# A change to a kernel

A Trainium2 kernel in raw Bass for eight cores. Each change is traced through the code before it is run; then its result is given, and at the end why.

## The inputs

From the reference program:

~~~python
D_MODEL = 2048
BATCH = 4
SEQ = 2048
DEPTH = 1
DEC_BATCH = 128
DEC_SEQ = 8
CHUNK = 128
A_WIDTH = 1024
A_GROUPS = 4
A_GROUP_DIM = A_WIDTH // A_GROUPS
B_WIDTH = 1024
CONV_W = 3
N_MEM = 256
X_HEADS = 4
X_HEAD_DIM = D_MODEL // X_HEADS
D_FF = 4 * D_MODEL
EPS = 1e-6
IN_WIDTHS = (A_WIDTH, A_WIDTH, B_WIDTH, B_WIDTH, B_WIDTH, D_MODEL, D_MODEL)
IN_WIDTH = sum(IN_WIDTHS)
IN_SPLITS = tuple(int(s) for s in np.cumsum(IN_WIDTHS)[:-1])
def setup_inputs(seed: int = 0) -> dict:
    key = jax.random.key(seed)
    ks = jax.random.split(key, 32)
    f32 = jnp.float32
    def nrm(k, shape, scale=1.0):
        return jax.random.normal(k, shape, f32) * scale
    def gain(k, shape):
        return 1.0 + 0.1 * jax.random.normal(k, shape, f32)
    return {
        "x_prompt": nrm(ks[0], (BATCH, SEQ, D_MODEL)),
        "x_sample": nrm(ks[1], (DEC_BATCH, DEC_SEQ, D_MODEL)),
        "state_conv": nrm(ks[2], (DEPTH, DEC_BATCH, CONV_W - 1, B_WIDTH)),
        "cache_mem_k": nrm(ks[3], (DEPTH, DEC_BATCH, N_MEM, X_HEADS, X_HEAD_DIM)),
        "cache_mem_v": nrm(ks[4], (DEPTH, DEC_BATCH, N_MEM, X_HEADS, X_HEAD_DIM)),
        "mem_prompt": nrm(ks[5], (BATCH, N_MEM, D_MODEL)),
        "norm_mix_g": gain(ks[6], (DEPTH, D_MODEL)),
        "w_in": nrm(ks[7], (DEPTH, D_MODEL, IN_WIDTH), D_MODEL ** -0.5),
        "ln_v_g": gain(ks[8], (DEPTH, A_WIDTH)),
        "ln_v_b": nrm(ks[9], (DEPTH, A_WIDTH), 0.02),
        "w_spatial": nrm(ks[10], (DEPTH, A_GROUPS, CHUNK, CHUNK), CHUNK ** -0.5),
        "b_spatial": gain(ks[11], (DEPTH, A_GROUPS, CHUNK)),
        "conv_w": nrm(ks[12], (DEPTH, CONV_W, B_WIDTH), CONV_W ** -0.5),
        "w_branch_a": nrm(ks[13], (DEPTH, A_WIDTH, D_MODEL), A_WIDTH ** -0.5),
        "w_branch_b": nrm(ks[14], (DEPTH, B_WIDTH, D_MODEL), B_WIDTH ** -0.5),
        "w_mix_out": nrm(ks[15], (DEPTH, D_MODEL, D_MODEL), D_MODEL ** -0.5),
        "norm_x_g": gain(ks[16], (DEPTH, D_MODEL)),
        "norm_mem_g": gain(ks[17], (DEPTH, D_MODEL)),
        "w_q": nrm(ks[18], (DEPTH, D_MODEL, D_MODEL), D_MODEL ** -0.5),
        "w_k": nrm(ks[19], (DEPTH, D_MODEL, D_MODEL), D_MODEL ** -0.5),
        "w_v": nrm(ks[20], (DEPTH, D_MODEL, D_MODEL), D_MODEL ** -0.5),
        "w_x_out": nrm(ks[21], (DEPTH, D_MODEL, D_MODEL), D_MODEL ** -0.5),
        "norm_mlp_g": gain(ks[22], (DEPTH, D_MODEL)),
        "w_up": nrm(ks[23], (DEPTH, D_MODEL, D_FF), D_MODEL ** -0.5),
        "w_down": nrm(ks[24], (DEPTH, D_FF, D_MODEL), D_FF ** -0.5),
        "norm_final_g": gain(ks[25], (D_MODEL,)),
    }
~~~

## The kernel

This version passes the check below. Parts that the changes do not touch are left out, as marked.

~~~python
import numpy as np
from contextlib import ExitStack
import concourse.bass as bass
import concourse.mybir as mybir
from concourse.bass_utils import run_bass_kernel_spmd
F32 = mybir.dt.float32
BF16 = mybir.dt.bfloat16
AF = mybir.ActivationFunctionType
ALU = mybir.AluOpType
AX = mybir.AxisListType
NCORES = 8
P = 128
D = 2048
KC = 16
NPR = 1024
NSM = 128
TO = NPR + NSM
TX = TO + 2
NT = 3
NW = TO // NT
AW = 1024
EPS = 1e-6
OFF_U, OFF_V, OFF_B, OFF_C, OFF_XIN, OFF_GA, OFF_GB = 0, 1024, 2048, 3072, 4096, 5120, 7168
SCALE = 512 ** -0.5
NB = 3
NKV = 11
SLAB = 4096
BLK = 1024
TH = TO // 2
TQ = TH // 2
PRODS = (2, 5, 1, 4, 3, 7, 6)
V_AFTER = {"cx1": 0, "bu0": 1, "bu1": 2, "bu2": 3, "bu3": 4, "bu4": 5, "bu5": 6, "bu6": 7}
CXBU = ["cx0", "cx1"] + [n for c in range(6) for n in ("bu%d" % c, "cx%d" % (c + 2))] + ["bu6", "bu7"]
def pe_order():
    o = [("x", k) for k in range(KC)]
    for s in range(3):
        for ti in range(9):
            if s or ti >= 7:
                o.append(("v", s, ti))
            if (s, ti) == (1, 3):
                o += [("rb", 0, 0), ("rb", 0, 1)]
            if (s, ti) == (1, 5):
                o.append(("rb", 0, 2))
            if s == 2 and ti < 4:
                o.append(("ms", ti))
            if (s, ti) == (2, 7):
# ... lines 47 to 56 left out
    for k in range(KC):
        o.append(("mix", k))
        if k:
            o.append(("st", 1, k - 1))
    o += [("qs",), ("st", 1, 15), ("qse",)]
    for c in range(4):
        o.append(("q", 0, c))
        o += [("k", 0, b) for b in range((0, 7, 10, 13)[c], (7, 10, 13, 16)[c])]
    o += [("sp", 0, p) for p in range(4)]
    for h in range(1, 4):
        n_vv = (0, 2, 2, 2, 2, 2, 3, 3) if h > 1 else (0, 0, 0, 4, 3, 3, 3, 3)
        o.append(("ss", h - 1))
        for i in range(8):
            o.append(("q" if i % 2 else "qa", h, i // 2))
            if i == 0:
                o.append(("ts", h - 1))
            if h == 1 and i in (1, 2):
                o.append(("tp", 0, i - 1))
            o += [("vv", h - 1, b) for b in range(sum(n_vv[:i]), sum(n_vv[:i + 1]))]
        o += [("pv", h - 1, 0), ("pv", h - 1, 1), ("sp", h, 0), ("pv", h - 1, 2), ("pv", h - 1, 3)]
        for k in range(KC):
            o += [("xo", h - 1, k), ("k", h, k)]
            if k in (3, 6, 9):
                o.append(("sp", h, k // 3))
            if k in (13, 15):
                o.append(("tp", h, (k - 13) // 2))
    o += [("ss", 3)] + [("pv", 3, c) for c in range(4)]
    for k in range(KC):
        o.append(("xp", k))
        if k == 0:
            o.append(("ts", 3))
        if k >= 2:
            o.append(("st", 2, k - 2))
        if k >= 1:
            o.append(("vv", 3, k - 1))
    o.append(("vv", 3, 15))
    o += [("xs", 0), ("xs", 1), ("st", 2, 14), ("st", 2, 15), ("sts", 2), ("up", 0, 0), ("rb", 2, 0), ("rb", 2, 1),
          ("rb", 2, 2), ("up", 0, 1)]
    o += [("up", 0, j) for j in range(2, KC)]
    for fg in range(4):
        if fg:
            o += [("up", fg, j) for j in range(KC)]
        for m in range(8):
            for i in PRODS:
                if i == 6 and fg == 3 and m:
                    o.append(("st3", m - 1))
                o.append(("dm", fg, m, i))
    o += [("st3", 7)] + [("rbf", t) for t in range(NT)]
    return o
def act_order():
    o = [("sq", 0, k) for k in range(KC)] + [("rs", 0)]
    for s in range(3):
        for ti in range(9):
            o += [("vc", s, ti), ("vs", s, ti)]
            if (s, ti) == (1, 3):
                o += [("rbc", 0, 0), ("rbc", 0, 1)]
            if (s, ti) == (1, 5):
                o.append(("rbc", 0, 2))
            if (s, ti) in ((1, 5), (1, 7), (2, 1), (2, 3)):
                o.append(("msq", {(1, 5): 0, (1, 7): 1, (2, 1): 2, (2, 3): 3}[s, ti]))
            if (s, ti) == (2, 4):
                o.append(("mrs",))
    o += [("mbc",), ("lnsq",)] + [("vn", ti) for ti in range(9)]
    for c in range(8):
        o += [(n, c) for n in ("cs", "t0", "t0s", "pl", "pss")]
        if c:
            o += [("Vb", c - 1, 0), ("Vo", c - 1), ("Vb", c - 1, 1)]
    o += [("Vb", 7, 0), ("Vo", 7), ("Vb", 7, 1)]
# ... lines 125 to 127 left out
    for k in range(KC):
        o += [("sq", 1, k), ("xn", 1, k)]
    o.append(("rs", 1))
    o += [("stc", 0)] + [("ex", 0, t) for t in range(8)]
# ... lines 132 to 138 left out
    for k in range(KC):
        o.append(("sq", 2, k))
        if k % 2:
            o.append(("xn", 2, k))
    o += [("osc", 3), ("sqs", 2), ("rs", 2)] + [("rbc", 2, t) for t in range(3)]
    for fg in range(4):
# ... lines 145 to 147 left out
def dve_order():
# ... lines 149 to 152 left out
    def tiles(*ts):
        return [(n, t) for t in ts for n in (("lg", "lb") if t < 8 else ("lg", "lf", "lb"))]
    def cx(c):
        return [("t1", c), ("t1h", c)], [(n, c) for n in ("p01", "p2", "ps", "ph", "a1", "a1s", "a2", "a2s", "cr")]
# ... lines 157 to 198 left out
    for fg in range(4):
        for c in range(8):
            if c == 7:
                o += [("wp", fg, 0), ("w1", fg, 0)]
            o.append(("ur", fg, 2 * c))
            if c:
                o += [(n, fg, c - 1) for n in ("h1", "h2", "h3", "h4")]
            o.append(("ur", fg, 2 * c + 1))
        o.append(("d2", fg, 0))
        o += [(n, fg, 7) for n in ("h1", "h2", "h3", "h4")]
        for m in range(8):
# ... lines 210 to 213 left out
            o += [("d7", fg, m), ("d6", fg, m)]
            if fg == 3 and m:
                o.append(("ss", m - 1))
    o += [("ss", 7), ("rc", 3)] + [("dgt", t) for t in range(NT)] + [("yt", t) for t in range(NT)]
    o += [("y", k) for k in range(1, KC)]
    return o
def slab_order():
# ... lines 221 to 235 left out
    for h in range(1, 4):
        o += [(("q", h, i), "w_q", 2 * h + i, ("q", h, 2 * i + 1)) for i in range(2)]
        o += [(("xo", h - 1, i), "w_xo", 2 * (h - 1) + i, ("xo", h - 1, 8 * i + 7)) for i in range(2)]
    o += [(("xo", 3, i), "w_xo", 6 + i, ("xs", 1)) for i in range(2)]
    for fg in range(4):
        o += [(("up", fg, i), "w_up", 8 * fg + i, ("up", fg, 2 * i + 1)) for i in range(8)]
        o += [(("down", fg, i), "w_down", 8 * fg + i, ("dm", fg, i, 6)) for i in range(8)]
    return o
def set_units():
    o = []
    for u in pe_order():
        n = u[0]
        if n == "C":
            o.append((u, "dve", ("t1h", u[1])))
        elif n == "I":
            o.append((u, "dve", ("ph", u[1])))
        elif n == "B":
            o.append((u, "dve", ("yb", u[1])))
        elif n == "U":
            o.append((u, "dve", ("ya", u[1])))
        elif n in ("GA", "GB"):
            o.append((u, "dve", ("g", u[1], 0 if n == "GA" else 1)))
        elif n in ("BA", "BB"):
            o.append((u, "dve", ("ma" if n == "BA" else "mc", u[1])))
        elif n == "mix":
            o.append((u, "dve", ("r1", u[1])))
        elif n == "qa" or (n == "q" and u[1] == 0):
            o.append((("q", u[1], u[2]), "dve", ("q", u[1], u[2])))
        elif n == "sp" and u[1] == 0 and u[2] != 2:
            o.append((u, "act", ("ex", 0, 2 * u[2] + 1)))
        elif n == "pv":
            o.append((u, "dve" if u[2] % 2 else "act", ("pvc", u[1], u[2])))
        elif n == "xo" or n == "xp":
            o.append((u, "dve", u))
        elif n == "xs":
            o.append((u, "dve", ("xsa", u[1])))
        elif n == "up":
            o.append((u, "dve", ("ur", u[1], u[2])))
    return o
def build_program():
    nc = bass.Bass("TRN2", target_bir_lowering=False, dynamic_dma_scratch_size=8192)
    def din(name, shape):
        return nc.dram_tensor(name, list(shape), F32, kind="ExternalInput").ap()
    def dout(name, shape):
        return nc.dram_tensor(name, list(shape), F32, kind="ExternalOutput").ap()
    xT = din("xT", [KC, P, TX])
    sconv = din("sconv", [P, 8, 32])
    ck = din("ck", [4, 16, P, 1024])
    cv = din("cv", [4, 16, P, 1024])
    mem = din("mem", [P, KC, 256])
    W = {n: din(n, [cnt, P, SLAB]) for n, cnt in (
        ("w_vx", 4), ("w_cx", 8), ("w_bu", 8), ("w_ga", 8), ("w_gb", 8), ("w_ab", 8), ("w_k", 8), ("w_v", 8),
        ("w_mix", 8), ("w_q", 8), ("w_xo", 8), ("w_up", 32), ("w_down", 32))}
    gains = din("gains", [P, 5, KC])
    cwt = din("cwt", [P, 8, 3])
    lnv = din("lnv", [2, AW])
    wsp = din("wsp", [P, 2, 4, P])
    bsp = din("bsp", [1, 4 * P])
    ident = din("ident", [P, P])
    triu = din("triu", [P, P])
    y_o = dout("y", [KC, P, TO])
    mk_o = dout("mk", [P, KC, P])
    mv_o = dout("mv", [P, D])
    convp_o = dout("convp", [P, 8, 2])
    convs_o = dout("convs", [P, 8, 16, 2])
    chunkv_o = dout("chunkv", [NSM, AW])
    PE = {n: i + 1 for i, n in enumerate(pe_order())}
    ACT = {n: i + 1 for i, n in enumerate(act_order())}
    DVE = {n: i + 1 for i, n in enumerate(dve_order())}
    slabs = slab_order()
    slab_at = {s[0]: i for i, s in enumerate(slabs)}
    first_up = slab_at["up", 0, 0]
    slab_slot = [i % NB if i < first_up else (first_up + (i - first_up) % 2) % NB for i in range(len(slabs))]
    sum_slot = (first_up + 2) % NB
    def slab_in(i):
        return 16 * sum(slab_slot[j] == slab_slot[i] for j in range(2, i + 1))
    def slab_before(i):
        return max(j for j in range(i) if slab_slot[j] == slab_slot[i])
    def v_number(s, ti):
        return ti - 7 if s == 0 else 2 + 9 * (s - 1) + ti
    def v_bank_reader(n):
        if n < 6:
            return ("vs", 0, n)
        m = n - 6
        return ("vs", 0, 7 + m) if m < 2 else ("vs", 1 + (m - 2) // 9, (m - 2) % 9)
# ... lines 321 to 328 left out
    with es:
        def sb(name, shape, dt=F32):
            return es.enter_context(nc.sbuf_tensor(name, list(shape), dt))
        def pst(name, shape, dt=F32):
            return es.enter_context(nc.psum_tensor(name, list(shape), dt))
        BIG = sb("BIG", [P, 16 * TX // 2 + 16 * TO // 2])
        X = BIG[:, 0:8 * TX].bitcast(BF16).rearrange("p (k t) -> p k t", k=KC)
        Y = BIG[:, 8 * TX:8 * TX + 8 * TO].bitcast(BF16).rearrange("p (k t) -> p k t", k=KC)
        R = BIG[:, 0:16 * TO].rearrange("p (k t) -> p k t", k=KC)
# ... lines 338 to 340 left out
        M = Mb.rearrange("p (k t) -> p k t", k=KC)
        H = M
        Q = Mb[:, 0:4 * TO].rearrange("p (c t) -> p c t", c=4)
        O = Mb[:, 4 * TO:8 * TO].rearrange("p (c t) -> p c t", c=4)
        pn = Mb[:, 8 * TO:8 * TO + 2048].rearrange("p (t m) -> p t m", t=8)
        expf = Mr[:, 5632:7680].rearrange("p (t m) -> p t m", t=8)
        PT = Mb[:, 15360:15360 + 2 * TO].rearrange("p (a t) -> p a t", a=2)
        expfs = Mr[:, 8832:9088]
        Zr = sb("Z", [P, 8 * TO])
        X2 = Zr[:, :].bitcast(BF16).rearrange("p (k t) -> p k t", k=KC)
# ... lines 351 to 357 left out
        junk = Zr[:, 8704:9216]
        xs = [Zr[:, 5252 + 1156 * i:5252 + 1156 * i + TX] for i in range(3)]
        G = Zr[:, 3204:3204 + 4 * TO].rearrange("p (q t) -> p q t", q=4)
        UW = sb("UW", [P, 4096 + 2308 + 1536 + 256])
        Ur = UW[:, 0:4096]
        mst = Ur[:, :].rearrange("p (k m) -> p k m", k=KC)
        KT = Ur[:, 0:2048].bitcast(BF16).rearrange("p (k m) -> p k m", k=KC)
        Vb = Ur[:, 2048:4096].bitcast(BF16).rearrange("p (a d) -> p a d", a=2)
        HS = UW[:, 0:12 * TH].bitcast(BF16).rearrange("p (c q t) -> p c q t", c=8, q=3)
# ... lines 367 to 369 left out
        S = UW[:, 4096:6404]
# ... lines 371 to 381 left out
        CA = UW[:, 6404:7940]
# ... lines 383 to 386 left out
        KX = sb("KX", [P, 2048])
        kvr = [t[:, c:c + 512].bitcast(BF16) for t, c in (
            (KX, 0), (KX, 512), (KX, 1024), (KX, 1536), (rbc, 0), (rbc, 512), (CA, 0), (CA, 512), (CA, 1024), (S, 1156),
            (S, 1668))]
        sts = UW[:, 7940:8196]
        rbm = sts[:, :]
        pns = sb("pns", [P, 256], BF16)
        triu_b = pns[:, 0:P]
        ident_f = sb("ident_f", [P, P])
        ident_b = sb("ident_b", [P, P], BF16)
        ones_f = sb("ones_f", [P, P])
        ones_b = sb("ones_b", [P, 2], BF16)
        gn = sb("gn", [P, 5, KC])
        cw = sb("cw", [P, 8, 3])
        pl = sb("pl", [P, 8, 2])
        st = sb("st", [P, 168])
        epsc, epsx = st[:, 0:1], st[:, 160:161]
        rt = st[:, 1:11]
        dgh = st[:, 11:13]
        mrt = st[:, 13:15]
        vsum = st[:, 16:43].rearrange("p (i s) -> p i s", i=9)
        vsq = st[:, 43:70].rearrange("p (i s) -> p i s", i=9)
        lnt = st[:, 88:160].rearrange("p (a i) -> p a i", a=8)
        mx = st[:, 16:24]
        nm = st[:, 24:32]
        sm = st[:, 32:40]
        ri = st[:, 40:48]
        smx, snm, ssm, sri = st[:, 48:49], st[:, 49:50], st[:, 50:51], st[:, 51:52]
        PS = pst("PS", [P, 8, 512])
        acc = [PS[:, 0:3, :], PS[:, 3:6, :]]
        mb = [PS[:, 6, :], PS[:, 7, :]]
        pair = {n: PS[:, b:b + 2, 0:TQ] for n, b in (("b", 4), ("c", 2), ("a", 0), ("d", 6))}
        st3 = PS[:, 7, 300:309]
        vbank = [acc[0][:, 0, :], acc[0][:, 1, :], acc[0][:, 2, :], acc[1][:, 0, :], acc[1][:, 1, :], acc[1][:, 2, :],
                 mb[0][:, :]]
        def sem(name):
            return es.enter_context(nc.semaphore(name))
        pe_unit, act_op, dve_op = sem("pe_unit"), sem("act_op"), sem("dve_op")
        const_in, lnv_in, mem_in = sem("const_in"), sem("lnv_in"), sem("mem_in")
        gn_in, ident_in, wsp_in = sem("gn_in"), sem("ident_in"), sem("wsp_in")
        v_in = [sem("v_in%d" % i) for i in range(4)]
        w_in = [sem("w_in%d" % b) for b in range(NB)]
        kv_in = [sem("kv_in%d" % b) for b in range(NKV)]
        xs_in = [sem("xs_in%d" % b) for b in range(3)]
        xr_in = [sem("xr_in%d" % k) for k in range(KC)]
        kst_out = sem("kst_out")
        chunkv_out, conv_out, y_out = sem("chunkv_out"), sem("conv_out"), sem("y_out")
        block = es.enter_context(nc.Block())
        def t3(ap):
            return ap.rearrange("p (a t) -> p a t", a=NT)
        def q2(ap):
            return ap.rearrange("p (a t) -> p a t", a=2)
        def twice(ap):
            return ap.unsqueeze(1).to_broadcast([P, 2, 2, TQ])
        def h_of(j):
            return j // 2 + 8 * (j % 2)
        def vb_of(s, ti):
            return vbank[ti] if s == 0 and ti < 7 else vbank[v_number(s, ti) % 6]
        def v_cols(s):
            return slice(0, 512) if s == 0 else slice(256 + 256 * s, 512 + 256 * s)
        def acc_of(u):
            return acc[set_at[u] % 2]
        def sp_bank(h, p):
            return mb[1][:, :] if h or p == 2 else acc_of(("sp", h, p))[:, 0, :]
        @block.sync
        def _(e):
            e.dma_start(out=gn[:, :, :], in_=gains[:, :, :]).then_inc(gn_in, 16)
            for k in range(KC):
                if k == 3:
                    e.dma_start(out=ident_f[:, :], in_=ident[:, :]).then_inc(ident_in, 16)
                if k >= 3:
                    e.wait_ge(act_op, ACT["sq", 0, k - 3])
                    e.wait_ge(dve_op, DVE["X", k - 3])
                e.dma_start(out=xs[k % 3], in_=xT[k, :, :]).then_inc(xs_in[k % 3], 16)
            e.dma_start(out=mst, in_=mem[:, :, :]).then_inc(mem_in, 16)
            for dst, src in ((cw[:, :, :], cwt[:, :, :]), (sconvT, sconv[:, :, :]),
                             (bspb.rearrange("p g t -> p (g t)").unsqueeze(1), bsp[0:1, :].partition_broadcast(P))):
                e.dma_start(out=dst, in_=src).then_inc(const_in, 16)
            e.dma_start(out=lng.unsqueeze(1), in_=lnv[0:1, :].partition_broadcast(P)).then_inc(lnv_in, 16)
            e.dma_start(out=lnb.unsqueeze(1), in_=lnv[1:2, :].partition_broadcast(P)).then_inc(lnv_in, 16)
# ... lines 467 to 491 left out
        def _(e):
# ... lines 493 to 507 left out
            for need, _, what, i in sorted(loads, key=lambda x: (x[0], x[2] != "w", x[1])):
# ... lines 509 to 516 left out
                else:
                    _, h, b = kv_units[i]
                    src = ck if what == "k" else cv
                    if i == 4:
                        e.wait_ge(conv_out, 32)
                    e.dma_start(out=kvr[i % NKV], in_=src[h, b, :, :]).then_inc(kv_in[i % NKV], 16)
        @block.tensor
        def _(e):
            def slab(name, nk=KC):
                i = slab_at[name]
                e.wait_ge(w_in[slab_slot[i]], slab_in(i))
                return wbuf[:, slab_slot[i], :].rearrange("p (k n) -> p k n", k=nk)
            def take_set(u):
                n = set_at[u]
                if n >= 2:
                    _, eng, op = sets[n - 2]
                    if eng == "act":
                        e.wait_ge(act_op, ACT[op])
                    else:
                        e.wait_ge(dve_op, DVE[op])
                else:
                    e.wait_ge(act_op, ACT["vs", 2, 8])
                return acc[n % 2]
            def linear(a, wb, col, src, k0=0, ks=range(KC), nk=KC, halo=False):
                for k in ks:
                    for t in range(NT):
                        w = NW + 2 if halo and t == NT - 1 else NW
                        m = e.matmul(a[:, t, 0:w], lhsT=wb[:, k0 + k, col:col + P],
                                     rhs=src[:, k0 + k, t * NW:t * NW + w], start=(k == 0), stop=(k == nk - 1))
                return m
            def stat(bank, k, tiles):
                for t in range(tiles):
                    c0 = t * P if t < 9 else TX - P
                    m = e.matmul(bank[:, t:t + 1], lhsT=sqr[:, k % 2, c0:c0 + P], rhs=ones_b[:, 0:1],
                                 start=(k == 0 and t == 0), stop=(k == KC - 1), skip_group_check=True)
                return m
            for u in pe_order():
# ... lines 554 to 676 left out
                elif kind in ("qs", "qse"):
                    ws = [slab(("q", 0, i)) for i in range(2)]
                    e.wait_ge(act_op, ACT["xn", 1, 14 if kind == "qs" else 15])
                    for k in (range(15) if kind == "qs" else range(15, KC)):
                        for c in range(4):
# ... lines 682 to 694 left out
                elif kind in ("qa", "q"):
# ... lines 696 to 698 left out
                    wb = slab(("q", h, c // 2))
                    linear(a, wb, (c % 2) * P, X2, ks=range(8) if kind == "qa" else range(8, KC)).then_inc(pe_unit, 1)
                elif kind == "sp":
                    h, p = u[1], u[2]
# ... lines 703 to 769 left out
                elif kind == "pv":
                    h, c = u[1], u[2]
                    a = take_set(u)
                    if c == 0:
                        e.wait_ge(act_op, ACT["tpc", h, 1])
                    for hf in range(2):
                        for mt in range(2):
                            m = e.matmul(a[:, hf, :], lhsT=Vb[:, mt, (4 * h + c) * P:(4 * h + c + 1) * P],
                                         rhs=PT[:, mt, hf * 512:(hf + 1) * 512], start=(mt == 0), stop=(mt == 1))
                    m.then_inc(pe_unit, 1)
                elif kind == "xo":
                    h, k = u[1], u[2]
                    a = take_set(u)
                    wb = slab(("xo", h, k // 8), 4)
                    if k == 0:
                        e.wait_ge(act_op, ACT["pvc", h, 0])
                        e.wait_ge(dve_op, DVE["pvc", h, 1])
                        linear(a, wb, 0, O, 0, range(2), 4)
                        e.wait_ge(act_op, ACT["pvc", h, 2])
                        linear(a, wb, 0, O, 0, range(2, 3), 4)
                        e.wait_ge(dve_op, DVE["pvc", h, 3])
                        linear(a, wb, 0, O, 0, range(3, 4), 4).then_inc(pe_unit, 1)
                    else:
                        linear(a, wb, (k % 8) * P, O, 0, range(4), 4).then_inc(pe_unit, 1)
                elif kind == "xp":
                    k = u[1]
                    a = take_set(u)
                    wb = slab(("xo", 3, k // 8), 4)
                    if k == 0:
                        e.wait_ge(act_op, ACT["pvc", 3, 2])
                        e.wait_ge(dve_op, DVE["pvc", 3, 3])
                    for c in range(4):
                        for hf in range(2):
                            m = e.matmul(a[:, hf, :], lhsT=wb[:, c, (k % 8) * P:(k % 8 + 1) * P],
                                         rhs=O[:, c, hf * 512:(hf + 1) * 512], start=(c == 0), stop=(c == 3))
                    m.then_inc(pe_unit, 1)
                elif kind == "xs":
                    a = take_set(u)
                    if u[1] == 0:
                        e.wait_ge(act_op, ACT["osc", 3])
                    for k in (range(12) if u[1] == 0 else range(12, KC)):
                        wb = slab(("xo", 3, k // 8), 4)
                        for c in range(4):
                            m = e.matmul(a[:, (k % 12) // 4, (k % 4) * P:(k % 4 + 1) * P],
                                         lhsT=wb[:, c, (k % 8) * P:(k % 8 + 1) * P], rhs=O[:, c, NPR:TO],
                                         start=(c == 0), stop=(c == 3))
                    m.then_inc(pe_unit, 1)
                elif kind == "sts":
                    e.wait_ge(act_op, ACT["sqs", 2])
                    for k in range(KC):
                        m = e.matmul(mb[0][:, 8:9], lhsT=sqsm[:, k, :], rhs=ones_b[:, 0:1], start=False,
                                     stop=(k == KC - 1), skip_group_check=True)
                    m.then_inc(pe_unit, 1)
                elif kind == "up":
                    fg, j = u[1], u[2]
                    a = take_set(u)
                    if fg and j < 2:
                        e.wait_ge(dve_op, DVE["d3" if j == 0 else "d7", fg - 1, 7])
                    wb = slab(("up", fg, j // 2))
                    if (fg, j) == (0, 0):
                        e.wait_ge(act_op, ACT["xn", 2, 15])
                        e.wait_ge(dve_op, DVE["xns",])
                    linear(a, wb, (j % 2) * P, X2).then_inc(pe_unit, 1)
                elif kind == "dm":
                    fg, m, i = u[1], u[2], u[3]
                    raw = slab(("down", fg, m), 32)
                    ws = wbuf[:, sum_slot, :].rearrange("p (k n) -> p k n", k=32)
                    if i == 2:
                        e.wait_ge(dve_op, DVE["w1", fg, m])
                        if m:
                            e.wait_ge(dve_op, DVE["d4", fg, m - 1])
                        else:
                            e.wait_ge(act_op, ACT["us", fg, 14])
                        wt, out, first = ws[:, 8:16, :], pair["b"], True
                        rhs = [M[:, c, 0:TH] for c in range(8)]
                    elif i == 5:
                        if m:
                            e.wait_ge(dve_op, DVE["d3", fg, m - 1])
                        else:
                            e.wait_ge(dve_op, DVE["ur", fg, 15])
                        wt, out, first = ws[:, 0:8, :], pair["c"], True
                        rhs = [M[:, 8 + c, TH:TO] for c in range(8)]
                    elif i == 1:
                        if m:
                            e.wait_ge(dve_op, DVE["d7", fg, m - 1])
                        wt, out, first = ws[:, 16:24, :], pair["a"], True
                        rhs = [HS[:, c, 2, :] for c in range(8)]
                    elif i == 4:
                        e.wait_ge(dve_op, DVE["d2", fg, m])
                        wt, out, first = raw[:, 8:16, :], pair["b"], False
                        rhs = [M[:, 8 + c, 0:TH] for c in range(8)]
                    elif i == 3:
                        e.wait_ge(dve_op, DVE["d5", fg, m])
                        wt, out, first = raw[:, 0:8, :], pair["c"], False
                        rhs = [M[:, c, TH:TO] for c in range(8)]
                    elif i == 7:
                        e.wait_ge(dve_op, DVE["d1", fg, m])
                        e.wait_ge(dve_op, DVE["w3", fg, m])
                        wt, out, first = raw[:, 16:24, :], pair["a"], False
                        rhs = [HS[:, c, 1, :] for c in range(8)]
                    else:
# ... lines 871 to 873 left out
                        else:
                            e.wait_ge(act_op, ACT["rbc", 2, 2])
                        wt, out, first = raw[:, 24:32, :], pair["d"], True
                        rhs = [HS[:, c, 0, :] for c in range(8)]
                    for c in range(8):
                        if m == 0 and c == 7 and i == 5:
                            e.wait_ge(act_op, ACT["us", fg, 15])
                        if m == 0 and c == 7 and i == 1:
                            e.wait_ge(dve_op, DVE["h2", fg, 7])
                        if m == 0 and c == 7 and i == 4:
                            e.wait_ge(dve_op, DVE["h4", fg, 7])
                        for hf in range(2):
                            mm = e.matmul(out[:, hf, :], lhsT=wt[:, c, :], rhs=rhs[c][:, hf * TQ:(hf + 1) * TQ],
                                          start=(first and c == 0), stop=(c == 7), skip_group_check=True)
                    mm.then_inc(pe_unit, 1)
                elif kind == "st3":
# ... lines 890 to 894 left out
                    for k in (2 * m, 2 * m + 1):
                        for t in range(9):
                            mm = e.matmul(st3[:, t:t + 1], lhsT=sqz[:, k % 4, t * P:(t + 1) * P], rhs=ones_b[:, 0:1],
                                          start=(k == 2 * m and t == 0), stop=(k == 2 * m + 1), skip_group_check=True)
                    mm.then_inc(pe_unit, 1)
                elif kind == "rbf":
# ... lines 901 to 906 left out
        def _(e):
            for u in act_order():
                kind = u[0]
                if kind == "sq":
# ... lines 911 to 920 left out
                    elif k >= 2:
                        e.wait_ge(pe_unit, PE["x", k - 2] if n == 0 else PE["st", n, k - 2])
                    e.activation(out=sqz[:, k % 4, :] if n == 3 else sqr[:, k % 2, 0:w], in_=xs[k % 3] if n == 0 else R[:, k, 0:w],
                                 func=AF.Square).then_inc(act_op, 1)
                elif kind == "xn":
                    n, k = u[1], u[2]
                    w = TO if n == 1 else NPR
                    e.activation(out=X2[:, k, 0:w], in_=R[:, k, 0:w], func=AF.Copy, scale=gn[:, n, k:k + 1]).then_inc(
                        act_op, 1)
                elif kind == "sqs":
                    e.wait_ge(dve_op, DVE["xsa", 1])
                    e.activation(out=sqsm, in_=R[:, :, NPR:TO], func=AF.Square).then_inc(act_op, 1)
                elif kind == "rs":
# ... lines 934 to 937 left out
                    else:
                        e.wait_ge(pe_unit, (PE["x", 15], PE["st", 1, 15], PE["sts", 2])[n])
                    if n == 2:
                        e.wait_ge(act_op, ACT["sqs", 2])
# ... lines 942 to 944 left out
                elif kind == "vc":
                    s, ti = u[1], u[2]
                    e.wait_ge(pe_unit, PE["x", 15] if s == 0 and ti < 7 else PE["v", s, ti])
                    n = 256 if s else 512
                    e.activation(out=vraw[:, ti, v_cols(s)], in_=vb_of(s, ti)[:, 0:n], func=AF.Copy,
# ... lines 950 to 957 left out
                elif kind == "rbc":
                    n, t = u[1], u[2]
                    w = NW + 2 if n == 0 and t == 2 else NW
                    e.wait_ge(pe_unit, PE["rb", n, t])
                    e.copy(out=rbc[:, t * NW:t * NW + w], in_=mb[t % 2][:, 0:w]).then_inc(act_op, 1)
                elif kind == "lnsq":
                    e.wait_ge(dve_op, DVE["ln", 5])
# ... lines 965 to 1035 left out
                elif kind == "stc":
                    e.wait_ge(pe_unit, PE["k", u[1], 15])
                    e.copy(out=sts[:, :], in_=mb[0][:, 0:256]).then_inc(act_op, 1)
                elif kind == "sex":
                    e.wait_ge(dve_op, DVE["snm", u[1]])
# ... lines 1041 to 1057 left out
                elif kind == "us":
                    fg, j = u[1], u[2]
                    e.wait_ge(dve_op, DVE["ur", fg, j])
                    e.activation(out=H[:, h_of(j), :], in_=tu, func=AF.Square).then_inc(act_op, 1)
        @block.vector
        def _(e):
            for u in dve_order():
# ... lines 1065 to 1149 left out
                elif kind == "lb":
# ... lines 1151 to 1157 left out
                    else:
                        e.wait_ge(dve_op, DVE["lf", 8])
                        e.tensor_copy(out=o, in_=src).then_inc(dve_op, 1)
                elif kind == "t1":
                    c = u[1]
# ... lines 1163 to 1170 left out
                elif kind == "p01":
# ... lines 1172 to 1176 left out
                    e.tensor_tensor(out=pbuf[:, 2:2 + 2 * NW].rearrange("p (a t) -> p a t", a=2),
                                    in0=acc_of(("I", c))[:, 0:2, 0:NW],
                                    in1=t1[:, 0:2 * NW].rearrange("p (a t) -> p a t", a=2), op=ALU.mult).then_inc(
                        dve_op, 1)
                elif kind == "p2":
                    c = u[1]
                    e.tensor_tensor(out=pbuf[:, 2 + 2 * NW:2 + NPR], in0=acc_of(("I", c))[:, 2, 0:NPR - 2 * NW],
                                    in1=t1[:, 2 * NW:NPR], op=ALU.mult).then_inc(dve_op, 1)
                elif kind == "ps":
                    c = u[1]
# ... lines 1187 to 1192 left out
                    e.tensor_tensor(out=pbuf[:, 0:2], in0=acc_of(("I", c))[:, 2, NW:NW + 2], in1=t1[:, TO:TX],
                                    op=ALU.mult).then_inc(dve_op, 1)
# ... lines 1195 to 1261 left out
                elif kind == "g":
                    j, h = u[1], u[2]
                    q = 2 * (j % 2) + h
                    src = ("GA" if h == 0 else "GB", j)
                    e.wait_ge(pe_unit, PE[src])
                    if j >= 2:
                        e.wait_ge(dve_op, DVE["mm", j - 2])
# ... lines 1269 to 1273 left out
                elif kind in ("ma", "mc"):
                    j, h = u[1], (0 if kind == "ma" else 1)
                    q = 2 * (j % 2) + h
                    src = ("BA" if h == 0 else "BB", j)
                    e.wait_ge(pe_unit, PE[src])
                    e.wait_ge(act_op, ACT["sg", j, h])
                    e.tensor_tensor(out=t3(G[:, q, :]), in0=acc_of(src)[:, :, 0:NW], in1=t3(G[:, q, :]),
# ... lines 1281 to 1291 left out
                elif kind == "mdg":
                    e.wait_ge(dve_op, DVE["mrc",])
                    e.wait_ge(pe_unit, PE["rb", 0, 2])
                    e.tensor_tensor(out=mdg, in0=ident_f[:, :].unsqueeze(1).to_broadcast([P, 2, P]),
                                    in1=mrt.unsqueeze(2).to_broadcast([P, 2, P]), op=ALU.mult).then_inc(dve_op, 1)
# ... lines 1297 to 1306 left out
                elif kind in ("r1", "xo"):
                    k = u[-1]
                    src = ("mix", k) if kind == "r1" else u
                    if kind == "r1":
                        e.wait_ge(xr_in[k], 16)
                    e.wait_ge(pe_unit, PE[src])
                    e.tensor_tensor(out=t3(R[:, k, :]), in0=acc_of(src)[:, :, 0:NW], in1=t3(R[:, k, :]),
                                    op=ALU.add).then_inc(dve_op, 1)
                elif kind == "qs":
                    e.wait_ge(pe_unit, PE["qse",])
                    e.tensor_copy(out=Q[:, :, NPR:TO], in_=mb[0][:, :].rearrange("p (c t) -> p c t", c=4)).then_inc(
                        dve_op, 1)
                elif kind == "q" and u[1] == 0:
                    c = u[2]
                    e.wait_ge(pe_unit, PE[u])
                    e.tensor_copy(out=Q[:, c, 0:NPR], in_=acc_of(u)[:, 0:2, :].rearrange("p a t -> p (a t)")).then_inc(
                        dve_op, 1)
                elif kind == "q":
                    h, c = u[1], u[2]
                    e.wait_ge(pe_unit, PE[u])
                    e.tensor_copy(out=t3(Q[:, c, :]), in_=acc_of(u)[:, :, 0:NW]).then_inc(dve_op, 1)
                elif kind == "mx":
                    h, p = u[1], u[2]
# ... lines 1330 to 1347 left out
                    e.tensor_reduce(out=smx, in_=mb[0][:, 256:512], axis=AX.X, op=ALU.max).then_inc(dve_op, 1)
                elif kind == "snm":
                    e.wait_ge(dve_op, DVE["smx", u[1]])
                    e.scalar_tensor_tensor(out=snm, in0=smx, scalar=-1.0, in1=rt[:, 8:9], op0=ALU.mult,
                                           op1=ALU.mult).then_inc(dve_op, 1)
                elif kind == "sri":
                    e.wait_ge(act_op, ACT["sex", u[1]])
                    e.reciprocal(out=sri, in_=ssm).then_inc(dve_op, 1)
                elif kind == "spn":
                    e.wait_ge(dve_op, DVE["sri", u[1]])
                    e.tensor_scalar(out=pns[:, :], in0=expfs, scalar1=sri, scalar2=None, op0=ALU.mult).then_inc(
                        dve_op, 1)
                elif kind == "pvc":
                    h, c = u[1], u[2]
                    e.wait_ge(pe_unit, PE["pv", h, c])
                    e.tensor_copy(out=O[:, c, 0:NPR], in_=acc_of(("pv", h, c))[:, 0:2, :].rearrange(
                        "p a t -> p (a t)")).then_inc(dve_op, 1)
                elif kind == "xp":
                    k = u[1]
                    r = R[:, k, 0:NPR].rearrange("p (a t) -> p a t", a=2)
                    e.wait_ge(pe_unit, PE[u])
                    e.tensor_tensor(out=r, in0=acc_of(u)[:, 0:2, :], in1=r, op=ALU.add).then_inc(dve_op, 1)
                elif kind == "xn":
                    k = u[2]
                    e.wait_ge(dve_op, DVE["xp", k])
                    e.tensor_scalar(out=X2[:, k, 0:NPR], in0=R[:, k, 0:NPR], scalar1=gn[:, 2, k:k + 1], scalar2=None,
                                    op0=ALU.mult).then_inc(dve_op, 1)
                elif kind == "xsa":
                    ks = slice(0, 12) if u[1] == 0 else slice(12, KC)
                    n = 12 if u[1] == 0 else 4
                    src = acc_of(("xs", u[1]))[:, :, :].rearrange("p a t -> p (a t)")[:, 0:n * P]
                    e.wait_ge(pe_unit, PE["xs", u[1]])
                    e.tensor_tensor(out=R[:, ks, NPR:TO], in0=src.rearrange("p (k t) -> p k t", k=n),
                                    in1=R[:, ks, NPR:TO], op=ALU.add).then_inc(dve_op, 1)
                elif kind == "xns":
                    e.wait_ge(dve_op, DVE["xsa", 1])
                    e.tensor_tensor(out=X2[:, :, NPR:TO], in0=R[:, :, NPR:TO],
                                    in1=gn[:, 2, :].unsqueeze(2).to_broadcast([P, KC, P]), op=ALU.mult).then_inc(
                        dve_op, 1)
                elif kind == "ur":
                    fg, j = u[1], u[2]
                    e.wait_ge(pe_unit, PE["up", fg, j])
                    if j:
                        e.wait_ge(act_op, ACT["us", fg, j - 1])
                    elif fg == 0:
                        e.wait_ge(act_op, ACT["rbc", 2, 2])
                    e.scalar_tensor_tensor(out=t3(tu), in0=acc_of(("up", fg, j))[:, :, 0:NW], scalar=0.0,
                                           in1=t3(rbc[:, 0:TO]), op0=ALU.max, op1=ALU.mult).then_inc(dve_op, 1)
                elif kind in ("wp", "w1"):
                    fg, m = u[1], u[2]
                    i = slab_at["down", fg, m]
                    raw, ws = wbuf[:, slab_slot[i], :], wbuf[:, sum_slot, :]
                    if kind == "wp":
                        e.wait_ge(w_in[slab_slot[i]], slab_in(i))
                        e.wait_ge(pe_unit, PE["dm", fg, m - 1, 5] if m else PE["up", fg, 0])
                        e.tensor_tensor(out=ws[:, 0:2 * BLK], in0=raw[:, 0:2 * BLK], in1=raw[:, 2 * BLK:4 * BLK],
                                        op=ALU.add).then_inc(dve_op, 1)
                    else:
                        if m:
                            e.wait_ge(pe_unit, PE["dm", fg, m - 1, 1])
                        e.tensor_tensor(out=ws[:, 2 * BLK:3 * BLK], in0=raw[:, 0:BLK], in1=raw[:, BLK:2 * BLK],
# ... lines 1409 to 1434 left out
                elif kind in ("d1", "d2", "d3", "d4", "d5", "d6", "d7"):
# ... lines 1436 to 1447 left out
                    elif i in (4, 3):
                        o = r[:, :, 0 if i == 4 else 1, :, :]
                        e.tensor_tensor(out=o, in0=twice(pair["b" if i == 4 else "c"]), in1=o, op=ALU.add).then_inc(
                            dve_op, 1)
                    else:
                        o = r[:, 0 if i == 7 else 1, 0 if i == 7 else 1, :, :]
                        e.tensor_tensor(out=o, in0=pair["d" if i == 6 else "a"], in1=o, op=ALU.add).then_inc(dve_op, 1)
                elif kind == "ss":
                    m = u[1]
# ... lines 1457 to 1475 left out
                elif kind == "y":
                    k = u[1]
                    e.scalar_tensor_tensor(out=t3(R[:, k, :]), in0=t3(R[:, k, :]), scalar=gn[:, 3, k:k + 1],
                                           in1=acc[0][:, :, 0:NW], op0=ALU.mult, op1=ALU.mult).then_inc(
                        dve_op, 1)
    return nc
_CACHE = {}
def _program():
    if "nc" not in _CACHE:
        _CACHE["nc"] = build_program()
    return _CACHE["nc"]
def _slabs(w, ncol=256):
    rows, cols = w.shape
    return np.ascontiguousarray(w.reshape(rows // P, P, cols // ncol, ncol).transpose(2, 1, 0, 3)).reshape(
        cols // ncol, P, -1)
def _make_in_maps(x_prompt, x_sample, state_conv, cache_mem_k, cache_mem_v, mem_prompt,
# ... lines 1492 to 1495 left out
    A = lambda a: np.ascontiguousarray(np.asarray(a, dtype=f))
    x_prompt, x_sample = A(x_prompt), A(x_sample)
    state_conv, cache_mem_k, cache_mem_v, mem_prompt = A(state_conv), A(cache_mem_k), A(cache_mem_v), A(mem_prompt)
    def fm(gv):
        return np.asarray(gv, dtype=f).reshape(KC, P).T
# ... lines 1501 to 1513 left out
    def cols(off, n=AW):
        return wi[:, off:off + n].reshape(D, n // P, P)
    def pair(a, b):
        return np.concatenate([a, b], axis=2).reshape(D, -1)
    wa, wb = A(w_branch_a[0]), A(w_branch_b[0])
# ... lines 1519 to 1575 left out
def kernel(**inputs):
    in_maps = _make_in_maps(**inputs)
    nc = _program()
    res = run_bass_kernel_spmd(nc, in_maps, core_ids=list(range(NCORES)))
    return _assemble(res.results)
~~~

## The check

Each version is built for the chip and then run in the instruction-level simulator with its race detector on. The run must end, and the outputs must be finite and agree with the reference within bounds. A version can fail by a data race, a semaphore race, a deadlock, NaN or inf, wrong values, a read of memory that it has not written, or a refusal by the build. The simulator fills memory that was never written with NaN and refuses most reads of bytes that still belong to an earlier tile.

## Change 1, to the kernel above

~~~diff
--- before.py
+++ after.py
@@ -90,8 +90,8 @@
         if k >= 1:
             o.append(("vv", 3, k - 1))
     o.append(("vv", 3, 15))
-    o += [("xs", 0), ("xs", 1), ("st", 2, 14), ("st", 2, 15), ("sts", 2), ("up", 0, 0), ("rb", 2, 0), ("rb", 2, 1),
-          ("rb", 2, 2), ("up", 0, 1)]
+    o += [("upa", 0), ("xs", 0), ("xs", 1), ("st", 2, 14), ("st", 2, 15), ("upa", 1), ("sts", 2), ("up", 0, 0),
+          ("rb", 2, 0), ("rb", 2, 1), ("rb", 2, 2), ("up", 0, 1)]
     o += [("up", 0, j) for j in range(2, KC)]
     for fg in range(4):
         if fg:
@@ -267,9 +267,10 @@
             o.append((u, "dve" if u[2] % 2 else "act", ("pvc", u[1], u[2])))
         elif n == "xo" or n == "xp":
             o.append((u, "dve", u))
-        elif n == "xs":
-            o.append((u, "dve", ("xsa", u[1])))
-        elif n == "up":
+        elif u == ("upa", 0):
+            o.append((("xs", 0), "dve", ("xsa", 0)))
+            o.append((("up", 0, 0), "dve", ("ur", 0, 0)))
+        elif n == "up" and u != ("up", 0, 0):
             o.append((u, "dve", ("ur", u[1], u[2])))
     return o
 def build_program():
@@ -415,7 +416,7 @@
         PS = pst("PS", [P, 8, 512])
         acc = [PS[:, 0:3, :], PS[:, 3:6, :]]
         mb = [PS[:, 6, :], PS[:, 7, :]]
-        pair = {n: PS[:, b:b + 2, 0:TQ] for n, b in (("b", 4), ("c", 2), ("a", 0), ("d", 6))}
+        pair = {n: PS[:, b:b + 2, 0:TQ] for n, b in (("b", 0), ("c", 2), ("a", 4), ("d", 6))}
         st3 = PS[:, 7, 300:309]
         vbank = [acc[0][:, 0, :], acc[0][:, 1, :], acc[0][:, 2, :], acc[1][:, 0, :], acc[1][:, 1, :], acc[1][:, 2, :],
                  mb[0][:, :]]
@@ -804,13 +805,15 @@
                                          rhs=O[:, c, hf * 512:(hf + 1) * 512], start=(c == 0), stop=(c == 3))
                     m.then_inc(pe_unit, 1)
                 elif kind == "xs":
-                    a = take_set(u)
                     if u[1] == 0:
+                        a = take_set(u)
                         e.wait_ge(act_op, ACT["osc", 3])
+                    else:
+                        a = acc_of(("up", 0, 0))
                     for k in (range(12) if u[1] == 0 else range(12, KC)):
                         wb = slab(("xo", 3, k // 8), 4)
                         for c in range(4):
-                            m = e.matmul(a[:, (k % 12) // 4, (k % 4) * P:(k % 4 + 1) * P],
+                            m = e.matmul(a[:, k // 4 if u[1] == 0 else 2, (k % 4) * P:(k % 4 + 1) * P],
                                          lhsT=wb[:, c, (k % 8) * P:(k % 8 + 1) * P], rhs=O[:, c, NPR:TO],
                                          start=(c == 0), stop=(c == 3))
                     m.then_inc(pe_unit, 1)
@@ -819,6 +822,24 @@
                     for k in range(KC):
                         m = e.matmul(mb[0][:, 8:9], lhsT=sqsm[:, k, :], rhs=ones_b[:, 0:1], start=False,
                                      stop=(k == KC - 1), skip_group_check=True)
+                    m.then_inc(pe_unit, 1)
+                elif kind == "upa":
+                    t = u[1]
+                    if t == 0:
+                        a = take_set(("up", 0, 0))
+                        e.wait_ge(act_op, ACT["xn", 2, 15])
+                        e.wait_ge(dve_op, DVE["xn", 2, 14])
+                    wb = slab(("up", 0, 0))
+                    for k in range(KC):
+                        m = e.matmul(acc_of(("up", 0, 0))[:, t, 0:NW], lhsT=wb[:, k, 0:P],
+                                     rhs=X2[:, k, t * NW:(t + 1) * NW], start=(k == 0), stop=(k == KC - 1))
+                    m.then_inc(pe_unit, 1)
+                elif u == ("up", 0, 0):
+                    e.wait_ge(dve_op, DVE["xns",])
+                    wb = slab(u)
+                    for k in range(KC):
+                        m = e.matmul(acc_of(u)[:, 2, 0:NW], lhsT=wb[:, k, 0:P], rhs=X2[:, k, 2 * NW:TO],
+                                     start=(k == 0), stop=(k == KC - 1))
                     m.then_inc(pe_unit, 1)
                 elif kind == "up":
                     fg, j = u[1], u[2]
@@ -826,9 +847,6 @@
                     if fg and j < 2:
                         e.wait_ge(dve_op, DVE["d3" if j == 0 else "d7", fg - 1, 7])
                     wb = slab(("up", fg, j // 2))
-                    if (fg, j) == (0, 0):
-                        e.wait_ge(act_op, ACT["xn", 2, 15])
-                        e.wait_ge(dve_op, DVE["xns",])
                     linear(a, wb, (j % 2) * P, X2).then_inc(pe_unit, 1)
                 elif kind == "dm":
                     fg, m, i = u[1], u[2], u[3]
@@ -1375,7 +1393,7 @@
                 elif kind == "xsa":
                     ks = slice(0, 12) if u[1] == 0 else slice(12, KC)
                     n = 12 if u[1] == 0 else 4
-                    src = acc_of(("xs", u[1]))[:, :, :].rearrange("p a t -> p (a t)")[:, 0:n * P]
+                    src = acc_of(("xs", 0)).rearrange("p a t -> p (a t)") if u[1] == 0 else acc_of(("up", 0, 0))[:, 2, :]
                     e.wait_ge(pe_unit, PE["xs", u[1]])
                     e.tensor_tensor(out=R[:, ks, NPR:TO], in0=src.rearrange("p (k t) -> p k t", k=n),
                                     in1=R[:, ks, NPR:TO], op=ALU.add).then_inc(dve_op, 1)
~~~

### Trace

1. The diff, hunk by hunk.
 - `pe_order`: adds `("upa", 0)` before `("xs", 0)` and `("upa", 1)` before `("sts", 2)`. `("up", 0, 0)` stays after `sts`.
 - `set_units`: `xs` entries go. `upa 0` contributes sets `("xs", 0)` and `("up", 0, 0)`, and the loop skips the real `("up", 0, 0)`.
 - `pair`: "b" moves from banks 4-5 to 0-1, "a" from 0-1 to 4-5.
 - PE `xs`: `xs 1` writes bank index 2 of `acc_of(("up", 0, 0))`.
 - PE `upa` and `("up", 0, 0)` branches: new matmuls into three banks, with waits on `xn` and `xns`.
 - PE `up`: the old (0, 0) waits go.
 - DVE `xsa`: new source expressions.

2. Set parity. Before, the tail was xp 15, xs 0, xs 1, up 0 0, up 0 1. Now it is xp 15, xs 0, up 0 0, up 0 1, so every `up` set flips. The absolute parity depends partly on left-out `pe_order` lines, but the passing code fixes it. Its `dm` i=2, m=0 waits only for `us fg 14` before writing pair "b" at banks 4-5, while `up 15` may still be unread. So `up 14` was in acc[1] and `up 15` in acc[0]. Hence xp 15 was in acc[0], xs 0 in acc[1], xs 1 in acc[0] and up 0 0 in acc[1]. Now: xs 0 in acc[1] (banks 3-5), up 0 0 in acc[0] (banks 0-2), up 0 1 in acc[1]. Each fg has 16 `up` sets, so parity holds in all four groups.

3. Does the pair swap match the flip? Even j now sits in banks 0-2, odd j in 3-5.
 - m=0, i=2 writes banks 0-1 after `us fg 14`, which waits on `ur fg 14`: the reader of 0-2 is done.
 - i=5 writes 2-3 after `ur fg 15`: bank 3 is free, bank 2 already was.
 - i=1 writes 4-5, later on PE than that wait.
 - For m>0 the waits d4, d3, d7 name pairs b, c, a, not banks.
 - Next group: `up fg 0` takes 0-2 (b and half of c) and waits d3; `up fg 1` takes 3-5 (half of c and a) and waits d7.

 The old layout had b with half of c under j=0 and a with half of c under j=1. The new one is its mirror, so whatever d-order the left-out `dve_order` lines give serves both. The `y` op reads acc[0]. The `rbf` body is left out, but it comes after `st3 7`, and b, like a, is finished before the last d6. The suspicion of a stale bank closes on the mirror.

4. Set reuse at the tail.
 - `upa 0` calls `take_set(("up", 0, 0))`, whose set n-2 is xp 15: DVE has read banks 0-1.
 - `xs 0` takes the set after xp 14: banks 3-5 are free.
 - `up 0 1` waits `xsa 0`, the reader of `xs 0`.
 - `up 0 2` waits `ur 0 0`.

 Taking set up 0 0 on PE before xs 0, against list order, is harmless because each wait names a fixed DVE count.

5. Bank 2 is written twice: `xs 1` (512 columns), then `("up", 0, 0)` (columns 0:384, start at k=0). Between them DVE must read `xs 1`. The chain is `e.wait_ge(dve_op, DVE["xns",])`, and `xns` waits `DVE["xsa", 1]`. This closes the overwrite. While `xsa 1` reads bank 2, PE may write only mb[0] (`st`, `sts`) and bank 1 (`upa 1`). The Trainium skill makes a collision a matter of the same bank and quadrant, so these do not collide. While `xsa 0` reads 3-5, PE writes bank 2, then mb[0] and bank 1. `up 0 1`, the next writer of 3-5, waits.

6. Accumulation flags. `upa 0`, `upa 1` and `up 0 0` each run 16 matmuls in a bank of their own, start at k=0, stop at k=15. The PSUM page says a start clears bits over the bank written only, so the interposed `xs` and `st` groups do not disturb banks 0 and 1, which are already closed. In `xs 1`, k=12..15 use columns 0, 128, 256, 384 of bank 2; each four-step group closes before the next start. In `xs 0`, `k // 4` gives 0, 1, 2 for k=0..11, as before.

7. Operands of the early matmuls. `upa` t=0 reads X2 columns 0:384 and t=1 reads 384:768, all below NPR=1024. ACT writes odd k, DVE even k, both over 0:1024. The waits are `ACT["xn", 2, 15]` and `DVE["xn", 2, 14]`; each engine's last such op covers its earlier ones by counted increments. `up 0 0` reads 768:1152: prompt columns are covered by the same PE waits, 1024:1152 by `xns`. `xns` writes only NPR:TO, disjoint from what `upa` reads.

8. Can PE block at `upa 0` for ever? ACT reaches `xn 2 15` after `sq 2 15`, which waits `st 2 13`; that unit is issued in the xp loop at k=15, before `upa 0`. `sq 2 14` waits `st 2 12`. The printed ACT loop puts `osc 3` after `xn 2 15`, so nothing there needs `xs`. `DVE["xn", 2, 14]` itself waits only `xp 14`; its place in `dve_order` is left out. An op placed behind `xsa 0` would cycle, but no printed line puts it there.

9. Weights. `slab(("up", 0, 0))` is now taken before `xs`. Its slot is `first_up % 3`, whose previous slab is index first_up-3, that is `("xo", 2, 1)`, released by `("xo", 2, 15)`, long past. The slabs released by `("xs", 1)` are xo 3 0 and xo 3 1, under `up 0 1`'s slot and `sum_slot`. So the load does not depend on `xs`; the load sort key is left out. Its release is still `("up", 0, 1)`, after all three uses. `wp` at m=0 waits `PE["up", 0, 0]`, after `xs 1` has read the old `sum_slot`.

10. Shapes, names and dispatch. `xsa 0` source is 3*512 = 1536 = 12*128; `xsa 1` source is 512 = 4*128. `set_at` loses `("xs", 1)`, and both its printed users were changed. The `u == ("up", 0, 0)` branch precedes `kind == "up"`, so no second `take_set` runs. `ur 0 0` reads all three banks after `PE["up", 0, 0]`, which follows both `upa` units on PE; the TensorE page says matmuls complete in program order.

11. Weighing. The riskiest new access is `up 0 0` reusing bank 2 after `xs 1`, closed by the `xns` wait; next is the parity flip, closed by the swapped pairs. The residue is the unseen position of `xn 2 14` on DVE. The forecast is a pass.

Verdict before the run: it passes the check (chance of passing: 90 in 100).

### Result

The version passed the check. It also gave the right result on a Trainium2 chip.

## Why change 1 passed

A near version failed with a data race:

~~~text
PsumBankConflict: PSUM bank conflict (core 0): DVE READ(PS) and the earlier PE WRITE(PS) both use PSUM bank 4, partitions 0-31, and nothing orders them: the earlier instruction is PE instruction #9727 and engine DVE is only synchronized with PE instructions through #9712.
Prior Instruction I-11357 :  PE Matmult out=[dt.float32@PS_set+2048:[[4096, 128], [1, 288]]] in=[dt.bfloat16@M_set+8064:[[18432, 128], [1, 288]], dt.bfloat16@wbuf_set+10112:[[12288, 128], [1, 128]]] start_tensor_calc=False stop_tensor_calc=True tile_size=(128, 128) tile_position=(0, 0) 
[cut]
~~~

From that version to this one:

~~~diff
--- before.py
+++ after.py
@@ -417,5 +417,5 @@
         acc = [PS[:, 0:3, :], PS[:, 3:6, :]]
         mb = [PS[:, 6, :], PS[:, 7, :]]
-        pair = {n: PS[:, b:b + 2, 0:TQ] for n, b in (("b", 4), ("c", 2), ("a", 0), ("d", 6))}
+        pair = {n: PS[:, b:b + 2, 0:TQ] for n, b in (("b", 0), ("c", 2), ("a", 4), ("d", 6))}
         st3 = PS[:, 7, 300:309]
         vbank = [acc[0][:, 0, :], acc[0][:, 1, :], acc[0][:, 2, :], acc[1][:, 0, :], acc[1][:, 1, :], acc[1][:, 2, :],
~~~

The easiest place to break was the down-projection's first product. `set_units` now gives `("xs", 1)` no set of its own, so every `up` accumulator changes parity: `("up", fg, 14)` moves to banks 0-2 and `("up", fg, 15)` to banks 3-5. For i == 2, m == 0 the PE waits on `DVE["w1", fg, m]` and `ACT["us", fg, 14]`. In `dve_order`, `w1` stands before `ur` 15, and `us` 14 follows only `ur` 14, so neither shows that `ur` 15 has been read. Pair "b" must therefore lie in the banks of `up` 14, and `("b", 0)` puts it there.

The near version kept `("b", 4)`. Its message names a PE write at PS+2048, which is 4*512, bank 4, with moving operand M+8064 = 7*1152: product 2, c = 7, hf = 0. That is its 15th matmul, and 9712 + 15 = 9727, so #9712 is the last matmul of `up` 15. The shown part of the message does not name the DVE reader, but a reader synchronized with the PE exactly through `up` 15 is `("ur", fg, 15)`: it waits for `PE["up", fg, j]` and reads banks 3-5.

With the swap, the writers of banks 3-5 come behind `e.wait_ge(dve_op, DVE["ur", fg, 15])` of i == 5. In the kernel before the change, `("b", 4)` was safe because `up` 15 then lay in banks 0-2. The rule, one bank and quadrant for one engine at a time unless ordered, is in the message and on the Trainium skill's PSUM page.

The trace in hindsight. Steps 2 and 3 decided it: the parity flip and the mirrored pairs. The absolute parity was inferred from the waits, and the near version's message now supports it.

Step 2 is false in "waits only for `us fg 14`": i == 2 also waits for its weight slab and `DVE["w1", fg, m]`. The inference survives, since `w1` precedes `ur` 15.

Step 5 is false in counting `sts` among the writes that may run while `xsa 1` reads bank 2: `sts` waits for `ACT["sqs", 2]`, and `sqs` waits for `DVE["xsa", 1]`. The conclusion stands.

Step 6 is false in "banks 0 and 1, which are already closed": bank 1's group, `upa 1`, starts after both `xs` units and the last `st`. Bank 0 alone is closed by then.

Step 8's doubt about where `xn 2 14` stands on DVE rested on left-out lines; the run ended, so no cycle was there. Step 7's even `k` on DVE rested on left-out lines too. Step 9 is false in "the load sort key is left out": the `sorted(loads, key=...)` line prints the key. What is left out is the building of `loads`, on which the load order rests.

To carry over. When a change adds or removes one entry in an alternating list of PSUM accumulators, recompute which banks each later unit gets, and check every fixed bank assignment against the exact reader that its wait names.
